# A change to a kernel

A Trainium2 kernel in raw Bass. Each change is traced through the code before it is run; then its result is given, and at the end why.

## The inputs

From the reference program:

~~~python
D_MODEL = 2048
BATCH = 1
SEQ = 256
DEPTH = 2
CHUNK = 64
Q_BLOCK = 128
N_A = DEPTH // 2
N_B = DEPTH - N_A
PLE_DIM = 256
RMS_EPS = 1e-6
NEG_INF = -1e30
SB_HEAD_DIM = 128
SB_HEADS = D_MODEL // SB_HEAD_DIM
SB_WIDTH = SB_HEADS * SB_HEAD_DIM
QK_NOPE_DIM = 128
QK_ROPE_DIM = 64
V_HEAD_DIM = 128
MLA_HEADS = D_MODEL // V_HEAD_DIM
Q_LORA_RANK = D_MODEL // 4
KV_LORA_RANK = D_MODEL // 4
MLA_WIDTH = MLA_HEADS * V_HEAD_DIM
QK_HEAD_DIM = QK_NOPE_DIM + QK_ROPE_DIM
ROPE_THETA = 10000.0
DEPTH_2 = 1
N_META = 16
MIX_WIDTH = D_MODEL
GLA_WIDTH = MIX_WIDTH // 2
POOL_WIDTH = MIX_WIDTH - GLA_WIDTH
GLA_HEADS = 4
GLA_DV = GLA_WIDTH // GLA_HEADS
GLA_DK = GLA_DV // 2
GLA_KW = GLA_HEADS * GLA_DK
GATE_RANK = 16
GATE_TAU = 16.0
POOL_WINDOWS = (2, 4, 8, 16)
POOL_GROUPS = len(POOL_WINDOWS)
POOL_GC = POOL_WIDTH // POOL_GROUPS
D_FF = 4 * D_MODEL
EPS = 1e-6
D_IN = 2 * GLA_KW + 2 * GLA_WIDTH + GATE_RANK + POOL_WIDTH
_drawn_inputs = setup_inputs
def setup_inputs(seed=0):
    out = dict(first_inputs(seed))
    for name, value in second_inputs(seed + 1).items():
        if name != "x":
            out[name + "_2"] = value
    return out
def setup_inputs(seed=0):
    import zlib
    import numpy as np
    out = dict(_drawn_inputs(seed))
    spreads = {}
    factors = {'norm1_w_2': 5.315,
     'gate_b_2': 6.104,
     'gla_norm_w_2': 8.0,
     'norm2_w_2': 14.298,
     'final_norm_w_2': 7.708,
     'pool_scale_2': 3.217}
    for name, (base, spread) in spreads.items():
        noise = np.random.default_rng([zlib.crc32(name.encode()), seed]).standard_normal(out[name].shape)
        drawn = base * np.exp(spread * noise) if base else spread * noise
        out[name] = __import__('jax').numpy.asarray(drawn.astype(out[name].dtype))
    for name, factor in factors.items():
        out[name] = (out[name] * factor).astype(out[name].dtype)
    return out
~~~

## The kernel

This version passes the check below. Parts that the changes do not touch are left out, as marked.

~~~python
from contextlib import ExitStack
import numpy as np
import concourse.bass as bass
from concourse import mybir
F32 = mybir.dt.float32
F32R = mybir.dt.float32r
ALU = mybir.AluOpType
ACT = mybir.ActivationFunctionType
AX = mybir.AxisListType.X
P = 128
SEQ = 256
TT = SEQ // P
D = 2048
KT = D // P
CH = 512
# ... lines 16 to 20 left out
HD = 128
ROPE = 64
LORA = 512
LK = LORA // P
QHEAD = HD + ROPE
CHUNK = 64
META = 16
GLA_H = 4
DK = 128
DV = 256
GKW = GLA_H * DK
GRANK = 16
TAU = 16.0
WINDOWS = (2, 4, 8, 16)
PGC = 256
DFF = 4 * D
# ... lines 37 to 43 stand in the diff
KVC = (LORA + ROPE) // 2
PUC = (352, 344, 344)
RING = 4
class Stage:
    def __init__(self, name, weight, chunks, units, kt, cols):
        self.name, self.weight, self.chunks, self.units, self.kt, self.cols = name, weight, chunks, units, kt, cols
        self.u0 = self.c0 = 0
def plan():
    deep = KT // 2
    st = [
        Stage("qk", "w_in_a", 8, deep, 2, CH), Stage("v", "w_in_a", 4, deep, 2, CH),
        Stage("g", "w_in_a", 4, deep, 2, CH), Stage("out_a", "w_out_a", 4, deep, 2, CH),
        Stage("ple0", "w_ple_proj", 4, 1, 2, CH), Stage("gate0", "w_ple_gate", 4, deep, 2, CH),
        Stage("ckv", "w_dkv", 2, deep, 2, KVC),
        Stage("cq", "w_in_b", 1, deep, 2, CH), Stage("uk", "w_uk", 4, 2, 2, CH), Stage("uv", "w_uv", 4, 2, 2, CH),
        Stage("uq", "w_uq", 1, 2, 2, 2 * QHEAD), Stage("attb", None, 11, 46, 2, CH),
        Stage("out_b", "w_out_b", 4, deep, 2, CH), Stage("ple1", "w_ple_proj", 4, 1, 2, CH),
# ... lines 61 to 70 left out
        s.u0, s.c0 = u, c
# ... lines 72 to 74 left out
def join(*hooks):
    return {u: [f for h in hooks for f in h.get(u, [])] for u in sorted({u for h in hooks for u in h})}
# ... lines 77 to 108 left out
def build(nc, w, const, out):
    S, units = plan()
    table, where = constants()
    ctx = ExitStack()
    with ctx:
# ... lines 114 to 121 left out
        KB = 1024
# ... lines 123 to 126 left out
        nat = sb("nat", [P, TT, D], F32, region(16 * KB))
# ... lines 128 to 131 left out
        ahi = sb("ahi", [P, KT, SEQ], F32R, r0)
        alo = sb("alo", [P, KT, SEQ], F32R, r0 + 16 * KB)
        bhi = sb("bhi", [P, KT, SEQ], F32R, r1)
        blo = sb("blo", [P, KT, SEQ], F32R, r1 + 16 * KB)
        stg = sb("stg", [P, 2, TT, CH], F32, stg_at)
        gains = sb("gains", [P, D], F32, r3)
# ... lines 138 to 141 left out
        gcol = sb("gcol", [P, P], F32, region(512))
        st_at = region(1024)
        ssq = sb("ssq", [P, TT, 4], F32, st_at)
        ssum = sb("ssum", [P, 8], F32, st_at + 64)
        root = sb("root", [P, 8], F32, st_at + 128)
        rs = sb("rs", [P, 8, 8], F32, st_at + 192)
# ... lines 148 to 156 left out
        pp = sb("pp", [P, TT, D], F32, r2)
# ... lines 158 to 169 left out
        turn = sb("turn", [P, TT, 2, ROPE // 2], F32, r4 + 9 * KB)
# ... lines 171 to 199 left out
        acc = [[ctx.enter_context(nc.psum_tensor(f"acc{p}{t}", [P, CH], F32)) for t in range(TT)] for p in range(2)]
        tp = [ctx.enter_context(nc.psum_tensor(f"tp{p}", [P, CH], F32)) for p in range(2)]
        xb = [ctx.enter_context(nc.psum_tensor(f"xb{p}", [P, CH], F32)) for p in range(2)]
# ... lines 203 to 206 left out
        GC = {"pre0": 0, "pre1": 16, "kv": 32, "norm1": 48, "norm2": 64, "kvl": 80, "ql": 84, "gla": 88, "pool": 90}
        RS = {"pre0": 0, "post": 1, "pre1": 2, "kvl": 3, "ql": 4, "norm1": 5, "norm2": 0, "final": 1}
        sems = {}
        def sem(name):
            if name not in sems:
                sems[name] = ctx.enter_context(nc.semaphore(name))
            return sems[name]
        raw_full = [sem(f"raw_full{i}") for i in range(RING)]
        hi_done, lo_done = sem("hi_done"), sem("lo_done")
        unit_used = sem("unit_used")
# ... lines 217 to 224 stand in the diff
        whole = ("gcol", "qk", "kr", "uk", "uq", "glr", "kinv", "qdec")
        BATCH, n_all, n_split = {}, 0, 0
        for name, fs in order:
            for f in range(fs) if isinstance(fs, int) else fs:
                BATCH[name, f] = (n_all, n_split)
                n_all += 1
                n_split += 0 if name in whole else 1
        def shape_of(u):
            s = max((s for s in S.values() if s.u0 <= u), key=lambda s: s.u0)
            if s.name == "attb":
                c, k = (u - s.u0) // 6, (u - s.u0) % 6
                return s.kt, 2 * QHEAD if slot_units(c)[k][0] else CH
            return s.kt, s.cols
# ... lines 238 to 241 left out
        def unit_source(s, j, uu):
# ... lines 243 to 255 left out
            col = base + j * s.cols
            return t[row:row + s.kt * P, bass.ds(col, s.cols)].rearrange("(k p) n -> p k n", p=P)
# ... lines 258 to 263 left out
        def _(sp):
            def load(s, j, uu, r=0):
                u = s.u0 + j * s.units + uu if isinstance(j, int) else s.u0 + uu
                if u >= RING or not isinstance(r, int):
                    sp.wait_ge(lo_done, u - RING + 1 + r)
                dst = raw[:, u % RING, 0:s.kt * s.cols].rearrange("p (k n) -> p k n", k=s.kt)
                sp.dma_start(dst, unit_source(s, j, uu)).then_inc(raw_full[u % RING], 16)
# ... lines 271 to 275 left out
            sp.dma_start(tab[:, 0:P], const[:, 0:P]).then_inc(sem("ident_in"), 16)
# ... lines 277 to 279 left out
            for name, i, key, n in rows:
                src = w[name] if i is None else w[name][i]
                sp.dma_start(gains[GC[key]:GC[key] + n, 0:P], src.rearrange("(a b) -> a b", b=P)).then_inc(sem("gain_rows_in"), 16)
            s = S["qk"]
            for uu in range(s.units):
                if uu < NCH:
                    c = slice(uu * CH, (uu + 1) * CH)
                    sp.dma_start(x[:, :, c], x_rows(w["x"][0])[:, :, c]).then_inc(sem(f"x_in{uu}"), 16)
                if uu == NCH:
                    for l in range(2):
                        sp.dma_start(psrc[:, l], x_rows(w["p"][l, 0])).then_inc(sem(f"p_in{l}"), 16)
                load(s, 0, uu)
            sp.dma_start(tab[:, P:], const[:, P:]).then_inc(sem("tab_in"), 16)
            s = S["qk"]
            with sp.Fori(1, s.chunks) as j:
# ... lines 295 to 299 left out
            sp.wait_ge(sem("attA_o"), HEADS // 2)
            sp.dma_start(gains[:, :], w["norm_post"][0:1, :].to_broadcast((P, D))).then_inc(sem("post_in0"), 16)
            stage("out_a", 1)
            for name in ("ple0", "gate0", "ckv", "cq", "uk", "uv", "uq"):
                stage(name)
            u = S["attb"].u0
            for c in range(SLOTS):
                for query, uu in slot_units(c):
                    sp.wait_ge(lo_done, u - RING + 1)
                    if query:
                        src = w["w_uq"][0, uu * 2 * P:(uu + 1) * 2 * P, (c + 1) * 2 * QHEAD:(c + 2) * 2 * QHEAD]
                    else:
                        src = w["w_in_b"][0, uu * 2 * P:(uu + 1) * 2 * P, LORA + c // 2 * CH:LORA + (c // 2 + 1) * CH]
                    cols = 2 * QHEAD if query else CH
                    sp.dma_start(raw[:, u % RING, 0:2 * cols].rearrange("p (k n) -> p k n", k=2),
                                 src.rearrange("(k p) n -> p k n", p=P)).then_inc(raw_full[u % RING], 16)
                    u += 1
            stage("out_b", 0, 1)
            sp.wait_ge(sem("attB_o"), HEADS // 2)
            sp.dma_start(gains[:, :], w["norm_post"][1:2, :].to_broadcast((P, D))).then_inc(sem("post_in1"), 16)
# ... lines 320 to 326 stand in the diff
            sp.wait_ge(x_done, 16)
            sp.dma_start(gw2[0:GRANK, :], w["gate_w2_2"][0]).then_inc(sem("gate_in"), 16)
            sp.dma_start(brow[0:1, :], w["gate_b_2"]).then_inc(sem("gate_in2"), 16)
            for name in ("pu0", "pu1", "q2", "pu2", "v2", "r2", "pool"):
                stage(name)
            sp.wait_ge(sem("gla_rs"), 1)
            sp.dma_start(gains[:, :], w["final_norm_w_2"].rearrange("(a b) -> a b", a=1).to_broadcast((P, D))).then_inc(sem("final_in"), 16)
            stage("out2")
            for b in range(DFF // D):
                stage(f"up{b}")
                stage(f"down{b}")
            for j in range(NCH):
                sp.wait_ge(sem("final_y"), TT * (j + 1))
                c = slice(j * CH, (j + 1) * CH)
                sp.dma_start(x_rows(out[0])[:, :, c], nat[:, :, c]).then_inc(sem("stored"), 16)
            sp.wait_ge(sem("stored"), 16 * NCH)
        @block.tensor
        def _(pe):
            b = [0]
            def product(s, j, hi, lo, r=0, rc=0, hooks={}, need=None, banks=None, meta=False, behind=1, before=None, free=None):
                u, c = s.u0 + j * s.units, s.c0 + j
                bank = banks or acc[c % 2]
                if free:
                    free()
                elif c >= 2:
                    pe.wait_ge(evac_act, c - behind + rc)
                    pe.wait_ge(evac_dve, c - behind + rc)
                if before:
                    before()
                for uu in range(s.units):
                    for hook in hooks.get(uu, []):
                        hook()
                    if need:
                        pe.wait_ge(tp_done, BATCH[need, uu][0] + 1)
                    unit(u + uu, bank, hi, lo, uu * s.kt, s.kt, s.cols, uu == 0, uu == s.units - 1, r, xb[c % 2] if meta else None)
# ... lines 362 to 392 left out
            def ready(name, f):
# ... lines 394 to 396 left out
                elif name in X_DONE:
                    pe.wait_ge(x_done, X_DONE[name] + j + 1)
                elif name == "mixed":
                    evacuated(S["r2"].c0 + j if f < 4 else S["pool"].c0 + j - 2)
                elif name == "x5":
                    pe.wait_ge(evac_dve, S["out2"].c0 + j + 1)
                else:
                    evacuated(S["g"].c0 + j if name == "ogA" else gate_chunk_at(j))
            def turn(name, f):
                ready(name, f)
                assert BATCH[name, f][0] == b[0], (name, f)
                pair(x if name.startswith("x") else nat, f)
            def turns(name, plan):
                return {uu: [lambda f=f: turn(name, f) for f in fs] for uu, fs in plan.items()}
# ... lines 411 to 418 left out
            def evacuated(c, r=0):
                pe.wait_ge(evac_act, c + 1 + r)
                pe.wait_ge(evac_dve, c + 1 + r)
# ... lines 422 to 461 left out
            def values(c):
                pe.wait_ge(sem("attA_w"), c + 1)
                if c % 2 == 0:
                    pe.wait_ge(evac_act, S["v"].c0 + c // 2 + 1)
                    pe.wait_ge(evac_dve, S["v"].c0 + c // 2 + 1)
                for i in range(2):
                    h, o, w_ = 2 * c + i, tp[0][:, i * SEQ:(i + 1) * SEQ], zA[:, c % 2, i, :]
                    v = slice(h * HD, (h + 1) * HD)
# ... lines 470 to 483 left out
            for j in range(1, 4):
                product(S["v"], j, ahi, alo, hooks=attention_of(j - 1))
            for j in range(4):
                hooks = attention_of(3 + j)
                if j == 3:
                    hooks = join(hooks, {5: [lambda: pe.wait_ge(sem("attA_o"), HEADS // 2)]}, turns("ogA", OG_EARLY))
                product(S["g"], j, ahi, alo, hooks=hooks)
            def turn_meta():
                pe.wait_ge(sem("meta_in"), 16)
                batch([(metax[0:META, k * P:(k + 1) * P], META, k * META) for k in range(KT)])
            def post(layer, y, x1, x2):
                ab = "ab"[layer]
                def gates_out():
                    pe.wait_ge(evac_act, gate_chunk_at(3) + 1)
                for j in range(4):
# ... lines 499 to 514 stand in the diff
                batch([(roped[:, t, :], P, t * P) for t in range(TT)])
            product(S["cq"], 0, ahi, alo, need="x2b", hooks=join(turns_staged("ckv", {4: [0], 5: [1]}, c + 1, c), {7: [turn_k_rope]}))
            pe.wait_ge(tp_done, b[0])
            s = S["uk"]
            for j in range(4):
                product(s, j, kvhi, kvlo)
                if j:
                    for f in (2 * j - 2, 2 * j - 1):
                        turn_part("uk", f, s.c0 + j - 1)
                if j == 0:
                    for f in range(2):
                        turn_part("cq", f, S["cq"].c0)
            s = S["uv"]
            for j in range(4):
                product(s, j, kvhi, kvlo)
# ... lines 530 to 538 left out
            def scores(c):
# ... lines 540 to 542 left out
                for i in range(2):
                    h = 2 * c + i
                    for o, qt, n in ((0, 0, P), (P, 1, SEQ)):
                        q = slice(qt * P, (qt + 1) * P)
                        pe.matmul(xb[i][:, o:o + n], qn[:, c % 2, i, q], knT[:, h, 0:n], start=True, stop=False)
                        mm = pe.matmul(xb[i][:, o:o + n], qr[:, c % 2, q], krT[:, i, 0:n], start=False, stop=True)
# ... lines 549 to 555 left out
            def outputs(c):
                pe.wait_ge(sem("attB_pt"), 2 * c + 2)
                for i in range(2):
                    o, cols = acc[0][0][:, i * SEQ:(i + 1) * SEQ], slice((2 * c + i) * HD, (2 * c + i + 1) * HD)
# ... lines 560 to 569 left out
            for c in range(SLOTS):
                more = c + 1 < SLOTS
                for k, (query, uu) in enumerate(slot_units(c)):
                    if k == 0:
                        scores(c)
                        if c and c % 2 == 0:
                            pe.wait_ge(evac_act, gate_chunk_at(c // 2 - 1) + 1)
# ... lines 577 to 595 left out
            product(S["pu0"], 0, bhi, blo, meta=True, before=lambda: pe.wait_ge(sem("norm1_rs"), 1))
# ... lines 597 to 614 left out
            def sums_to_end():
# ... lines 616 to 619 left out
                pe.matmul(xb[0][0:META, :], const_of("gla_after")[0:META, 0:META], loggM[0:META, :], start=True, stop=True).then_inc(sem("G"), 1)
# ... lines 621 to 640 left out
            def head_in(h):
# ... lines 642 to 657 left out
                pe.matmul(xb[1][:, DV:2 * DV], kendM[0:META, dk], vM[0:META, dv], start=True, stop=True).then_inc(sem("gla_ds"), 1)
# ... lines 659 to 691 left out
            for j in range(2):
                u, c = s.u0 + j, s.c0 + j
                pe.wait_ge(evac_act, c - 1)
                pe.wait_ge(evac_dve, c - 1)
                pe.wait_ge(lo_done, u + 1)
                for g in range(2):
                    for t in range(TT):
                        for k in range(2):
                            ct, tok = 4 * j + 2 * g + k, slice(t * P, (t + 1) * P)
                            o = acc[c % 2][t][:, g * PGC:(g + 1) * PGC]
                            cols = slice((2 * g + k) * PGC, (2 * g + k + 1) * PGC)
# ... lines 703 to 720 left out
        def _(act):
            ptr = [0]
            def split_to(target, r=0):
                for u in range(ptr[0], target):
                    kt, cols = shape_of(u)
# ... lines 726 to 729 left out
                    act.activation(whi[:, u % RING, 0:n], raw[:, u % RING, 0:n], ACT.Copy).then_inc(hi_done, 1)
                ptr[0] = max(ptr[0], target)
            def along(s, j, hooks={}, r=0):
                for uu in range(s.units):
                    split_to(min(s.u0 + j * s.units + uu + 4, units), r)
                    for hook in hooks.get(uu, []):
                        hook()
            def his(name, dst, gain, plan):
                return {uu: [lambda f=f: hi_batch(name, f, dst, gain) for f in fs] for uu, fs in plan.items()}
# ... lines 739 to 748 left out
            def ended(s, j, r=0):
                act.wait_ge(unit_used, s.u0 + (j + 1) * s.units + r)
            def hi_batch(name, f, dst, gain=None, at=None):
                n, k = BATCH[name, f][0], f if at is None else at
                act.wait_ge(tp_full, n + 1)
                src = tp[n % 2][:, :].rearrange("p (i t) -> p i t", i=2)
                if gain is None:
                    m = act.activation(dst[:, 2 * k:2 * k + 2, :], src, ACT.Copy)
                else:
                    for i in range(2):
                        m = act.activation(dst[:, 2 * k + i, :], src[:, i, :], ACT.Copy, scale=gcol[:, gain + 2 * k + i:gain + 2 * k + i + 1])
                m.then_inc(tp_hi, 1)
            def squares(norm, j, src, junk=None):
                for t in range(TT):
                    n = sq[0]
                    sq[0] += 1
                    if n >= 2:
                        act.wait_ge(sem("squares"), n if junk else n - 1)
                    act.activation((junk or xb[n % 2])[:, 0:CH], src[:, t, j * CH:(j + 1) * CH], ACT.Square,
                                   accum_out=ssq[:, t, j:j + 1]).then_inc(sem("squares"), 1)
            sq = [0]
            def sqrt_of(norm, n=TT, width=D):
                act.wait_ge(sem(f"{norm}_ssum"), 1)
                act.activation(root[:, 0:n], ssum[:, 0:n], ACT.Sqrt, scale=1.0 / width, bias=eps_col).then_inc(sem(f"{norm}_root"), 1)
            eps_col = eps[:, 0:1]
# ... lines 774 to 782 left out
            for uu in range(1, s.units):
                if uu < 6:
                    hi_batch("x0", uu + 2, ahi, GC["pre0"])
                else:
                    n = BATCH["p", uu - 6][0]
                    act.wait_ge(tp_full, n + 1)
                    act.activation(phi[:, uu - 6], tp[n % 2][:, :].rearrange("p (i t) -> p i t", i=2), ACT.Copy).then_inc(tp_hi, 1)
# ... lines 790 to 795 left out
            def qk_chunk(q, i=None):
# ... lines 797 to 799 left out
                scaled(stg[:, q % 2, 0, :], acc[q % 2][0][:, :], "pre0", 0).then_inc(evac_act, 1)
# ... lines 801 to 836 left out
            for j in range(4):
                along(s, j, attention_of(j - 1) if j else {})
                ended(s, j)
                scaled(vA[:, 0, j * CH:(j + 1) * CH], acc[(s.c0 + j) % 2][0][:, :], "pre0", 0).then_inc(evac_act, 1)
            def silu_out(bank, par, norm):
                for t in range(TT):
                    m = act.activation(stg[:, par, t, :], bank[t][:, :], ACT.Silu, scale=rs[:, RS[norm], t:t + 1])
                m.then_inc(evac_act, 1)
            s = S["g"]
            for j in range(4):
                along(s, j, join(attention_of(3 + j), his("ogA", bhi, None, OG_EARLY) if j == 3 else {}))
                ended(s, j)
                if j >= 2:
                    act.wait_ge(evac_dve, s.c0 + j - 1)
                silu_out(acc[(s.c0 + j) % 2], (s.c0 + j) % 2, "pre0")
            def meta_in():
                act.wait_ge(sem("meta_in"), 16)
                for i in range(4):
                    n = sq[0]
                    sq[0] += 1
                    act.wait_ge(sem("squares"), n - 1)
                    act.activation(xb[n % 2][0:META, 0:CH], metax[0:META, i * CH:(i + 1) * CH], ACT.Square,
                                   accum_out=ssqM[0:META, i:i + 1]).then_inc(sem("squares"), 1)
                act.wait_ge(sem("meta_zero"), 1)
                act.wait_ge(sem("meta_scaled"), 1)
                act.activation(metaT[:, :, 0:META], scaledM[:, :, :], ACT.Copy).then_inc(tp_hi, 1)
            def meta_root():
                act.wait_ge(sem("metan_ssum"), 1)
                act.activation(rootM[0:META, :], ssumM[0:META, :], ACT.Sqrt, scale=1.0 / D, bias=eps[0:META, 0:1]).then_inc(sem("metan_root"), 1)
            def post(layer, y, x1, x2, gain, norms):
                s = S[f"out_{'ab'[layer]}"]
                for j in range(4):
# ... lines 869 to 887 stand in the diff
                    def last_squares(j=j):
                        act.wait_ge(x_done, 8 * layer + 4 + j)
                        squares(norms, j - 1, x)
                    hooks = join({4: [last_squares]}, his(x2, bhi, gain, ALONG[j])) if j else his(x1, ahi, None, SPREAD)
                    along(s, j, join(hooks, {6: [meta_in], 7: [meta_root]}) if layer and j == 3 else hooks)
                    ended(s, j)
                    for t in range(TT):
                        m = act.activation(stg[:, p, t, :], acc[p][t][:, :], ACT.Sigmoid)
                    m.then_inc(evac_act, 1)
            def x_norm(layer, norms, junk=None):
                act.wait_ge(x_done, 8 * layer + 8)
                squares(norms, 3, x, junk)
                sqrt_of(norms)
            post(0, "ogA", "x1", "x2a", GC["kv"], "pre1")
            def latent_norm(c, p, norm):
                act.wait_ge(evac_act, c + 1)
                act.wait_ge(evac_dve, c + 1)
                squares(norm, 0, stg[:, p])
# ... lines 906 to 916 stand in the diff
                m = scaled(kraw[:, 0, i, :], acc[1 - p][0][:, CH - KVC:KVC], "pre1", 0)
            m.then_inc(evac_act, 1)
            latent_norm(s.c0 + 1, p, "kvl")
            s = S["cq"]
            p = s.c0 % 2
            along(s, 0, his("ckv", kvhi, GC["kvl"], {4: [0], 5: [1]}))
            ended(s, 0)
            scaled(stg[:, p, 0, :], acc[p][0][:, :], "pre1", 0).then_inc(evac_act, 1)
            latent_norm(s.c0, p, "ql")
            act.wait_ge(sem("kvl_rs"), 1)
            s = S["uk"]
            for j in range(4):
                p = (s.c0 + j) % 2
                along(s, j)
                ended(s, j)
                scaled(stg[:, p, 0, :], acc[p][0][:, :], "kvl", 0).then_inc(evac_act, 1)
                if j == 0:
                    for f in range(2):
                        hi_batch("cq", f, cqhi, GC["ql"])
            s = S["uv"]
            for j in range(4):
                p = (s.c0 + j) % 2
                along(s, j)
                ended(s, j)
                scaled(vB[:, 0, j * CH:(j + 1) * CH], acc[p][0][:, :], "kvl", 0).then_inc(evac_act, 1)
            act.wait_ge(sem("ql_rs"), 1)
            def queries_out(j):
                if j >= 2:
                    act.wait_ge(sem("q_roped"), j - 1)
                scaled(stg[:, j % 2, 0, 0:2 * QHEAD], acc[0][0][:, 0:2 * QHEAD], "ql", 0).then_inc(evac_act, 1)
            along(S["uq"], 0)
            ended(S["uq"], 0)
            queries_out(0)
            u = S["attb"].u0
            for c in range(SLOTS):
                for query, uu in slot_units(c):
                    if uu % 4 == 3:
                        if c:
                            act.wait_ge(sem("attB_out"), c)
                        for i in range(2):
                            act.wait_ge(sem("attB_t"), 2 * c + i + 1)
                            act.activation(pB[:, i, :], acc[0][i][:, 0:3 * P], ACT.Copy).then_inc(sem("attB_pt"), 1)
                    split_to(u + 4)
                    u += 1
                    if not query and uu % 4 == 0:
                        for i in range(2):
                            act.wait_ge(sem("attB_mx"), 2 * c + i + 1)
                            act.activation(sB[:, i, 0:P], sB[:, i, 0:P], ACT.Exp, bias=mx[:, i, 0:1], accum_out=den[:, c % 2, 2 * i:2 * i + 1])
                            act.activation(sB[:, i, P:3 * P], sB[:, i, P:3 * P], ACT.Exp, bias=mx[:, i, 1:2],
                                           accum_out=den[:, c % 2, 2 * i + 1:2 * i + 2]).then_inc(sem("attB_p"), 1)
# ... lines 967 to 977 left out
            def plain(name, j, dst, hooks={}):
# ... lines 979 to 981 left out
                scaled(dst, acc[(s.c0 + j) % 2][0][:, 0:s.cols], "norm1", 0).then_inc(evac_act, 1)
# ... lines 983 to 991 left out
            scaled(nat[:, 0, PU0], acc[s.c0 % 2][0][:, GRANK:PUC[0]], "norm1", 0).then_inc(evac_act, 1)
            other = xb[(S["pu1"].c0 + 1) % 2]
            soft = [stg[:, 1, t, :] for t in range(TT)] + [msc[0:META, :]]
            def gate_abs():
                act.wait_ge(evac_dve, S["pu0"].c0 + 1)
# ... lines 997 to 1008 left out
            def exps_from_start():
                for t in range(TT):
# ... lines 1011 to 1013 left out
                    act.activation(nat[:, t, 0:CH], tp[t][:, :], ACT.Exp, scale=-1.0 / TAU).then_inc(sem("eG"), 1)
            def exps_to_end():
                for t in range(TT):
                    act.wait_ge(sem("G"), 3 + t)
                    act.activation(nat[:, t, CH:2 * CH], tp[t][:, :], ACT.Exp, scale=1.0 / TAU).then_inc(sem("eG"), 1)
                act.wait_ge(sem("G"), 5)
                act.activation(oneM[0:META, :], xb[0][0:META, :], ACT.Exp, scale=1.0 / TAU).then_inc(sem("eG"), 1)
            def decays():
                act.wait_ge(sem("G"), 6)
                act.activation(decay[:, :, :], xb[1][:, 0:4 * GLA_H].rearrange("p (h n) -> p h n", h=GLA_H), ACT.Exp, scale=1.0 / TAU).then_inc(sem("decay"), 1)
# ... lines 1024 to 1027 left out
            def head_out(h):
                act.wait_ge(sem("gla_out"), h + 1)
                act.activation(nat[:, :, h * DV:(h + 1) * DV], tp[1][:, :].rearrange("p (t d) -> p t d", t=TT), ACT.Copy).then_inc(sem("gla_o"), 1)
                if h == 0:
                    act.wait_ge(evac_dve, S["v2"].c0 + 2)
                act.wait_ge(sem("gla_o"), h + 1)
                for t in range(TT):
                    n = sq[0]
                    sq[0] += 1
                    act.wait_ge(sem("squares"), n)
                    act.activation(msc[:, 0:DV], nat[:, t, h * DV:(h + 1) * DV], ACT.Square,
                                   accum_out=ssum[:, t * GLA_H + h:t * GLA_H + h + 1]).then_inc(sem("squares"), 1)
            def heads_root():
                act.wait_ge(sem("squares"), sq[0])
                act.activation(root[:, :], ssum[:, :], ACT.Sqrt, scale=1.0 / DV, bias=eps_col).then_inc(sem("gla_root"), 1)
            s = S["r2"]
            for j in range(2):
# ... lines 1045 to 1050 left out
                m.then_inc(evac_act, 1)
            s = S["pool"]
            for j in range(2):
# ... lines 1054 to 1056 left out
                act.activation(nat[:, 0, (2 + j) * CH:(3 + j) * CH], acc[c % 2][0][:, :], ACT.Copy).then_inc(evac_act, 1)
            for f in (2, 3):
                hi_mixed(f)
            def added(s, j):
# ... lines 1061 to 1063 left out
                act.activation(stg[:, p, 0, :], acc[p][0][:, :], ACT.Copy).then_inc(evac_act, 1)
            s = S["out2"]
            for j in range(4):
                def last_squares(j=j):
                    act.wait_ge(evac_dve, s.c0 + j)
# ... lines 1069 to 1071 left out
            def x5_norm():
                act.wait_ge(evac_dve, S["out2"].c0 + 4)
                squares("norm2", 3, x)
                sqrt_of("norm2")
            for q in range(DFF // D):
                s = S[f"up{q}"]
                for j in range(4):
# ... lines 1079 to 1085 left out
                    act.activation(stg[:, p, 0, :], acc[p][0][:, :], ACT.Relu, scale=rs[:, RS["norm2"], 0:1]).then_inc(sem("relu"), 1)
                    act.wait_ge(sem("relu"), n + 1)
                    act.activation(stg[:, p, 0, :], stg[:, p, 0, :], ACT.Square).then_inc(evac_act, 1)
                for j in range(4):
                    along(S[f"down{q}"], j, his(f"mlp{q}", ahi, None, LAST) if j == 0 else {})
                    added(S[f"down{q}"], j)
                    if q == DFF // D - 1:
                        act.wait_ge(evac_dve, S[f"down{q}"].c0 + j + 1)
# ... lines 1094 to 1096 left out
        def _(dve):
            ptr = [0]
            def split_to(target, r=0):
                for u in range(ptr[0], target):
                    kt, cols = shape_of(u)
# ... lines 1102 to 1106 left out
            def along(s, j, hooks={}, r=0):
                for uu in range(s.units):
                    split_to(min(s.u0 + j * s.units + uu + 4, units), r)
                    for hook in hooks.get(uu, []):
                        hook()
            def los(name, hi, lo, gain, plan):
                return {uu: [lambda f=f: lo_batch(name, f, hi, lo, gain) for f in fs] for uu, fs in plan.items()}
            def copies(name, dst, plan):
                return {uu: [lambda f=f: copy_batch(name, f, dst[:, 2 * f:2 * f + 2, :]) for f in fs] for uu, fs in plan.items()}
            def ended(s, j, r=0):
                dve.wait_ge(unit_used, s.u0 + (j + 1) * s.units + r)
            def bank(n):
                return tp[n % 2][:, :].rearrange("p (i t) -> p i t", i=2)
            def lo_batch(name, f, hi, lo, gain=None):
                n, k = BATCH[name, f]
                dve.wait_ge(tp_hi, k + 1)
                tiles = slice(2 * f, 2 * f + 2)
                if gain is None:
                    m = dve.tensor_tensor(lo[:, tiles, :], bank(n), hi[:, tiles, :].bitcast(F32), ALU.subtract)
                else:
                    for i in range(2):
                        g = gain(f, i) if callable(gain) else gain + 2 * f + i
                        m = dve.scalar_tensor_tensor(out=lo[:, 2 * f + i, :], in0=bank(n)[:, i, :], scalar=gcol[:, g:g + 1],
                                                     in1=hi[:, 2 * f + i, :].bitcast(F32), op0=ALU.mult, op1=ALU.subtract)
                m.then_inc(tp_done, 1)
# ... lines 1132 to 1137 left out
            def sum_squares(norm, squares_done, quarters=4):
                dve.wait_ge(sem("squares"), squares_done)
                dve.tensor_reduce(ssum[:, 0:TT], ssq[:, :, 0:quarters], AX, ALU.add).then_inc(sem(f"{norm}_ssum"), 1)
            def inverse_root(norm):
                dve.wait_ge(sem(f"{norm}_root"), 1)
                dve.reciprocal(rs[:, RS[norm.rstrip("01") if norm.startswith("post") else norm], 0:TT], root[:, 0:TT]).then_inc(sem(f"{norm}_rs"), 1)
            sq = [0]
            def norm_of(norm, n=8, quarters=4):
                sq[0] += n
                sum_squares(norm, sq[0], quarters)
                inverse_root(norm)
# ... lines 1149 to 1151 left out
            dve.tensor_copy(gcol[:, 0:98], tp[n % 2][:, 0:98]).then_inc(tp_done, 1)
# ... lines 1153 to 1168 left out
            def qk_chunk(q, i=None):
# ... lines 1170 to 1177 left out
                scaled(stg[:, q % 2, 1, :], acc[q % 2][1][:, :], "pre0", 1).then_inc(evac_dve, 1)
# ... lines 1179 to 1185 left out
            def softplus(c):
                dve.wait_ge(sem("attA_t"), 2 * (c + 1))
                dve.scalar_tensor_tensor(out=tA[:, :, :], in0=zA[:, c % 2], scalar=0.0, in1=tA[:, :, :], op0=ALU.max,
                                         op1=ALU.add).then_inc(sem("attA_m"), 1)
# ... lines 1190 to 1210 left out
            for j in range(4):
                along(s, j, attention_of(j - 1) if j else copies("qk", qkT, {4: [14, 15]}))
                ended(s, j)
                scaled(vA[:, 1, j * CH:(j + 1) * CH], acc[(s.c0 + j) % 2][1][:, :], "pre0", 1).then_inc(evac_dve, 1)
            def gated(c, p, j, outputs_done, n):
                dve.wait_ge(evac_act, c + 1)
                dve.wait_ge(outputs_done, n)
                cols = slice(j * CH, (j + 1) * CH)
                dve.tensor_tensor(nat[:, :, cols], nat[:, :, cols], stg[:, p, :, :], ALU.mult).then_inc(evac_dve, 1)
            s = S["g"]
            for j in range(4):
                along(s, j, join(attention_of(3 + j), los("ogA", bhi, blo, None, OG_EARLY) if j == 3 else {}))
                gated(s.c0 + j, (s.c0 + j) % 2, j, sem("attA_o"), 2 * (j + 1))
            rsM = rs[0:META, 7, 0:1]
            def meta_in():
                n, k = BATCH["meta", 0]
                dve.wait_ge(tp_full, n + 1)
                dve.tensor_tensor(scaledM[:, :, :], tp[n % 2][:, 0:KT * META].rearrange("p (k m) -> p k m", m=META),
                                  gcol[:, GC["norm1"]:GC["norm1"] + KT][:, :, None].to_broadcast((P, KT, META)), ALU.mult).then_inc(sem("meta_scaled"), 1)
                dve.wait_ge(tp_hi, k + 1)
                dve.tensor_tensor(metaT[:, :, 32:32 + META], scaledM[:, :, :], metaT[:, :, 0:META].bitcast(F32), ALU.subtract).then_inc(tp_done, 1)
                sq[0] += 4
                dve.wait_ge(sem("squares"), sq[0] + 6)
                dve.tensor_reduce(ssumM[0:META, :], ssqM[0:META, :], AX, ALU.add).then_inc(sem("metan_ssum"), 1)
            def meta_rs():
                dve.wait_ge(sem("metan_root"), 1)
                dve.reciprocal(rsM, rootM[0:META, :]).then_inc(sem("metan_rs"), 1)
            def post(layer, y, x1, x2, gain, norms):
                s = S[f"out_{'ab'[layer]}"]
                for j in range(4):
# ... lines 1241 to 1267 stand in the diff
                    hooks = los(x2, bhi, blo, gain, ALONG[j]) if j else los(x1, ahi, alo, None, SPREAD)
                    along(s, j, join(hooks, {6: [meta_in], 7: [meta_rs]}) if layer and j == 3 else hooks)
                    dve.wait_ge(evac_act, c + 1)
                    cols = slice(j * CH, (j + 1) * CH)
                    dve.tensor_tensor(pp[:, :, cols], pp[:, :, cols], stg[:, p, :, :], ALU.mult).then_inc(evac_dve, 1)
                    dve.wait_ge(evac_dve, c + 1)
                    dve.tensor_tensor(x[:, :, cols], x[:, :, cols], pp[:, :, cols], ALU.add).then_inc(x_done, 1)
# ... lines 1275 to 1285 stand in the diff
                m = scaled(kraw[:, 1, i, :], acc[1 - p][1][:, CH - KVC:KVC], "pre1", 1)
            m.then_inc(evac_dve, 1)
            norm_of("kvl", 2, 1)
            s = S["cq"]
            p = s.c0 % 2
            n = BATCH["kr", 0][0]
            def k_rope_out():
                dve.wait_ge(tp_full, n + 1)
                dve.wait_ge(sem("kr_zero"), 1)
                dve.tensor_copy(krT[0:ROPE, 0, :], tp[n % 2][0:ROPE, 0:SEQ])
                dve.tensor_copy(krT[ROPE:P, 1, :], tp[n % 2][ROPE:P, 0:SEQ]).then_inc(tp_done, 1)
            along(s, 0, join(los("ckv", kvhi, kvlo, GC["kvl"], {4: [0], 5: [1]}), {7: [k_rope_out]}))
            ended(s, 0)
            scaled(stg[:, p, 1, :], acc[p][1][:, :], "pre1", 1).then_inc(evac_dve, 1)
            norm_of("ql", 2, 1)
            s = S["uk"]
            for j in range(4):
                p = (s.c0 + j) % 2
                along(s, j)
                ended(s, j)
                scaled(stg[:, p, 1, :], acc[p][1][:, :], "kvl", 1).then_inc(evac_dve, 1)
# ... lines 1307 to 1309 left out
                if j == 0:
                    for f in range(2):
                        lo_batch("cq", f, cqhi, cqlo, GC["ql"])
            s = S["uv"]
            for j in range(4):
                p = (s.c0 + j) % 2
                along(s, j)
                ended(s, j)
                scaled(vB[:, 1, j * CH:(j + 1) * CH], acc[p][1][:, :], "kvl", 1).then_inc(evac_dve, 1)
# ... lines 1319 to 1321 left out
            def queries_out(j):
                if j >= 2:
                    dve.wait_ge(sem("q_roped"), j - 1)
                scaled(stg[:, j % 2, 1, 0:2 * QHEAD], acc[0][1][:, 0:2 * QHEAD], "ql", 1).then_inc(evac_dve, 1)
# ... lines 1326 to 1329 left out
            def scores_out(c):
                for i in range(2):
# ... lines 1332 to 1335 left out
                    dve.scalar_tensor_tensor(out=sB[:, i, :], in0=xb[i][:, 0:3 * P], scalar=QHEAD ** -0.5, in1=const_of("chunk_neg"),
                                             op0=ALU.mult, op1=ALU.add).then_inc(sem("attB_m"), 1)
                    dve.wait_ge(sem("attB_m"), h + 1)
                    dve.tensor_reduce(mx[:, i, 0:1], sB[:, i, 0:P], AX, ALU.max, negate=True)
                    dve.tensor_reduce(mx[:, i, 1:2], sB[:, i, P:3 * P], AX, ALU.max, negate=True).then_inc(sem("attB_mx"), 1)
            def outputs_over_sums(c):
# ... lines 1342 to 1344 left out
                dve.tensor_tensor(nat[:, :, c * 2 * HD:(c + 1) * 2 * HD].rearrange("p t (i d) -> p i t d", i=2),
                                  acc[0][0][:, :].rearrange("p (i t d) -> p i t d", i=2, t=TT),
                                  rden[:, c % 2, :].rearrange("p (i t) -> p i t", i=2)[:, :, :, None].to_broadcast((P, 2, TT, HD)),
                                  ALU.mult).then_inc(sem("attB_o"), 1)
# ... lines 1349 to 1378 left out
            def plain(name, j, dst, meta=None, hooks={}):
# ... lines 1380 to 1384 left out
                if meta is not None:
# ... lines 1386 to 1388 left out
                    if k:
                        dve.wait_ge(evac_dve, c)
                    dve.tensor_copy(tmp, xb[c % 2][32:32 + META, 0:s.cols]).then_inc(sem("meta_step"), 1)
                    dve.wait_ge(sem("meta_step"), 2 * k + 1)
                    dve.tensor_tensor(tmp, xb[c % 2][0:META, 0:s.cols], tmp, ALU.add).then_inc(sem("meta_step"), 1)
                    dve.wait_ge(sem("meta_step"), 2 * k + 2)
                    m = dve.tensor_scalar(meta, tmp, rsM, None, ALU.mult)
                m.then_inc(evac_dve, 1)
# ... lines 1397 to 1410 left out
            dve.wait_ge(evac_dve, s.c0)
            dve.tensor_copy(tmp, xb[s.c0 % 2][32:32 + META, 0:PUC[0]]).then_inc(sem("meta_step"), 1)
            dve.wait_ge(sem("meta_step"), 2 * k + 1)
            dve.tensor_tensor(tmp, xb[s.c0 % 2][0:META, 0:PUC[0]], tmp, ALU.add).then_inc(sem("meta_step"), 1)
            dve.wait_ge(sem("meta_step"), 2 * k + 2)
            dve.tensor_scalar(glrM[0:META, 0:GRANK], tmp[:, 0:GRANK], rsM, None, ALU.mult)
            dve.tensor_scalar(puM[0:META, 0:PUC[0] - GRANK], tmp[:, GRANK:PUC[0]], rsM, None, ALU.mult).then_inc(evac_dve, 1)
# ... lines 1418 to 1429 left out
            def keys_from_start():
                dve.wait_ge(sem("eG"), 4)
                dve.tensor_tensor(nat[:, :, 0:CH], nat[:, :, 0:CH], kend[:, :, :], ALU.mult).then_inc(sem("kinv"), 1)
            def keys_to_end():
                dve.wait_ge(sem("eG"), 7)
                dve.tensor_tensor(kend[:, :, :], kend[:, :, :], nat[:, :, CH:2 * CH], ALU.mult).then_inc(sem("kend"), 1)
                dve.tensor_tensor(kendM[0:META, :], kendM[0:META, :], oneM[0:META, :], ALU.mult).then_inc(sem("kend"), 1)
            def pooled_in(name, at, hooks):
# ... lines 1438 to 1444 left out
                dve.tensor_copy(dst, src[32:32 + META, 0:s.cols]).then_inc(sem("meta_step"), 1)
                dve.wait_ge(sem("meta_step"), 2 * k + 1)
                dve.tensor_tensor(dst, src[0:META, 0:s.cols], dst, ALU.add).then_inc(sem("meta_step"), 1)
                dve.wait_ge(sem("meta_step"), 2 * k + 2)
                dve.tensor_scalar(dst, dst, rsM, None, ALU.mult).then_inc(evac_dve, 1)
            pooled_in("pu1", PU1, {2: [latents_out]})
            plain("q2", 0, stg[:, 0, 1, :], None, {0: [log_gates], 4: [keys_from_start], 7: [keys_to_end]})
            def queries_from_start():
                dve.wait_ge(evac_act, S["q2"].c0 + 1)
                dve.wait_ge(evac_dve, S["q2"].c0 + 1)
                dve.scalar_tensor_tensor(out=stg[:, 0, :, :], in0=stg[:, 0, :, :], scalar=DK ** -0.5, in1=stg[:, 1, :, :],
                                         op0=ALU.mult, op1=ALU.mult).then_inc(sem("qdec"), 1)
# ... lines 1457 to 1467 left out
            def head_in(h):
# ... lines 1469 to 1476 left out
                dve.tensor_copy(st[:, 0, :], xb[1][:, DV:2 * DV]).then_inc(sem("gla_step"), 1)
# ... lines 1478 to 1510 left out
            def added(s, j):
# ... lines 1512 to 1514 left out
                x0, x1 = (x[:, t, j * CH:(j + 1) * CH] for t in range(TT))
# ... lines 1516 to 1625 left out
~~~

## The check

Each version is built for the chip and then run in the instruction-level simulator with its race detector on. The run must end, and the outputs must be finite and agree with the reference within bounds. A version can fail by a data race, a semaphore race, a deadlock, NaN or inf, wrong values, a read of memory that it has not written, or a refusal by the build. The simulator fills memory that was never written with NaN and refuses most reads of bytes that still belong to an earlier tile.

## Change 1, to the kernel above

~~~diff
--- before.py
+++ after.py
@@ -37,7 +37,7 @@
 LAST = {3: [6], 4: [7]}
 SPREAD = {1: [3], 2: [4], 3: [5], 4: [6], 5: [7]}
 OG_EARLY, OG_LATE = {5: [0], 6: [1], 7: [2]}, {0: [3], 1: [4], 2: [5], 3: [6], 4: [7]}
-LATE_B = {0: [4], 1: [5], 2: [6], 3: [7]}
+EACH = {f: [f] for f in range(8)}
 MIXED_LATE = {1: [4], 2: [5], 3: [6], 4: [7]}
 ALONG = {1: {4: [0], 5: [1]}, 2: {4: [2], 5: [3]}, 3: {4: [4], 5: [5]}}
 UNIT = 1024
@@ -217,8 +217,7 @@
         evac_act, evac_dve = sem("evac_act"), sem("evac_dve")
         tp_full, tp_hi, tp_done = sem("tp_full"), sem("tp_hi"), sem("tp_done")
         x_done = sem("x_done")
-        order = [("gcol", 1), ("x0", 8), ("p", 2), ("qk", 16), ("ogA", 8), ("x1", 8), ("x2a", [0, 1, 2, 3, 4, 5]),
-                 ("x2b", [0, 1, 2, 3]), ("x2a", [6, 7]), ("x2b", [4, 5, 6, 7]), ("ckv", 2), ("kr", 1),
+        order = [("gcol", 1), ("x0", 8), ("p", 2), ("qk", 16), ("ogA", 8), ("x1", 8), ("x2a", 8), ("x2b", 8), ("ckv", 2), ("kr", 1),
                  ("cq", 2), ("uk", 8), ("uq", 16), ("ogB", 8), ("x3", 8), ("x4", [0, 1, 2, 3, 4, 5]), ("meta", 1),
                  ("x4", [6, 7]), ("glr", 1), ("kinv", 2),
                  ("qdec", 2), ("pool", 4), ("mixed", 8), ("x5", 8)] + [(f"mlp{q}", 8) for q in range(DFF // D)]
@@ -320,7 +319,7 @@
             stage("out_b", 1)
             stage("ple1")
             stage("gate1", 0, 1)
-            sp.wait_ge(sem("post1_y"), 8)
+            sp.wait_ge(evac_dve, S["out_b"].c0 + 4)
             sp.dma_start(metax[0:META, :], w["meta_tokens_2"]).then_inc(sem("meta_in"), 16)
             stage("gate1", 1)
             stage("k2")
@@ -499,16 +498,16 @@
                     product(S[f"out_{ab}"], j, bhi, blo, need=y if j == 0 else None, free=gates_out if layer and j == 0 else None, hooks=turns(y, OG_LATE if layer == 0 else SPREAD) if j == 0 else {})
                 for j in range(4):
                     product(S[f"ple{layer}"], j, phi[:, layer], plo[:, layer])
-                for f in range(3):
-                    turn(x1, f)
+                    if j:
+                        turn(x1, j - 1)
                 for j in range(4):
                     hooks = turns(x2, ALONG[j]) if j else turns(x1, SPREAD)
                     if layer and j == 3:
                         hooks = join(hooks, {6: [turn_meta]})
                     product(S[f"gate{layer}"], j, ahi, alo, need=x1 if j == 0 else None, hooks=hooks)
             post(0, "ogA", "x1", "x2a")
-            product(S["ckv"], 0, bhi, blo, need="x2a", hooks=join(turns("x2b", {0: [0, 1], 1: [2, 3]}), turns("x2a", {4: [6], 5: [7]})))
-            product(S["ckv"], 1, bhi, blo, hooks=turns("x2b", LATE_B))
+            product(S["ckv"], 0, bhi, blo, need="x2a", hooks=turns("x2a", LAST))
+            product(S["ckv"], 1, bhi, blo, hooks=turns("x2b", EACH))
             c = S["ckv"].c0
             def turn_k_rope():
                 pe.wait_ge(sem("k_roped"), 1)
@@ -869,19 +868,27 @@
                     p = (s.c0 + j) % 2
                     along(s, j, his(y, bhi, None, OG_LATE if layer == 0 else SPREAD) if j == 0 else {})
                     ended(s, j)
-                    act.activation(nat[:, 0, j * CH:(j + 1) * CH], acc[p][0][:, :], ACT.Copy).then_inc(evac_act, 1)
-                    act.wait_ge(evac_act, s.c0 + j + 1)
-                    act.wait_ge(evac_dve, s.c0 + j + 1)
-                    squares("post", j, nat)
+                    act.wait_ge(sem("squares"), sq[0])
+                    if j:
+                        act.wait_ge(evac_act, s.c0 + j)
+                    for t in range(TT):
+                        m = act.activation(xb[t][:, 0:CH], acc[p][t][:, :], ACT.Square, accum_out=ssq[:, t, j:j + 1])
+                    m.then_inc(evac_act, 1)
+                    if j == 2:
+                        act.activation(root[:, TT:TT + 1], eps_col, ACT.Sqrt).then_inc(sem("sqrt_ready"), 1)
+                act.wait_ge(sem("sqrt_ready"), layer + 1)
+                act.wait_ge(evac_act, s.c0 + 4)
                 sqrt_of(f"post{layer}")
                 s = S[f"ple{layer}"]
                 for j in range(4):
                     p = (s.c0 + j) % 2
                     split_to(s.u0 + j + 4)
+                    if j:
+                        hi_batch(x1, j - 1, ahi)
                     ended(s, j)
-                    act.activation(pp[:, 0, j * CH:(j + 1) * CH], acc[p][0][:, :], ACT.Copy).then_inc(evac_act, 1)
-                for f in range(3):
-                    hi_batch(x1, f, ahi)
+                    for t in range(TT):
+                        m = act.activation(pp[:, t, j * CH:(j + 1) * CH], acc[p][t][:, :], ACT.Copy)
+                    m.then_inc(evac_act, 1)
                 s = S[f"gate{layer}"]
                 for j in range(4):
                     c, p = s.c0 + j, (s.c0 + j) % 2
@@ -906,11 +913,11 @@
                 sqrt_of(norm, width=LORA)
             s = S["ckv"]
             p = s.c0 % 2
-            along(s, 0, join(his("x2b", ahi, GC["pre1"], {0: [0, 1], 1: [2, 3]}), his("x2a", bhi, GC["kv"], {4: [6], 5: [7]}), {5: [lambda: x_norm(0, "pre1")]}))
+            along(s, 0, join(his("x2a", bhi, GC["kv"], LAST), {5: [lambda: x_norm(0, "pre1")]}))
             act.wait_ge(sem("pre1_rs"), 1)
             ended(s, 0)
             scaled(stg[:, p, 0, 0:KVC], acc[p][0][:, 0:KVC], "pre1", 0).then_inc(evac_act, 1)
-            along(s, 1, his("x2b", ahi, GC["pre1"], LATE_B))
+            along(s, 1, his("x2b", ahi, GC["pre1"], EACH))
             ended(s, 1)
             scaled(stg[:, p, 0, KVC:CH], acc[1 - p][0][:, 0:CH - KVC], "pre1", 0)
             for i in range(2):
@@ -1241,27 +1248,25 @@
                     p = (s.c0 + j) % 2
                     along(s, j, los(y, bhi, blo, None, OG_LATE if layer == 0 else SPREAD) if j == 0 else {})
                     ended(s, j)
-                    dve.tensor_copy(nat[:, 1, j * CH:(j + 1) * CH], acc[p][1][:, :]).then_inc(evac_dve, 1)
-                norm_of(f"post{layer}")
+                    if j == 0:
+                        dve.wait_ge(sem(f"post_in{layer}"), 16)
+                    for t in range(TT):
+                        m = dve.tensor_tensor(nat[:, t, j * CH:(j + 1) * CH], acc[p][t][:, :], gains[:, j * CH:(j + 1) * CH], ALU.mult)
+                    m.then_inc(evac_dve, 1)
+                dve.wait_ge(evac_act, s.c0 + 4)
+                dve.tensor_reduce(ssum[:, 0:TT], ssq[:, :, 0:4], AX, ALU.add).then_inc(sem(f"post{layer}_ssum"), 1)
+                inverse_root(f"post{layer}")
+                dve.wait_ge(evac_dve, s.c0 + 4)
                 dve.wait_ge(sem(f"post{layer}_rs"), 1)
-                dve.wait_ge(sem(f"post_in{layer}"), 16)
                 s = S[f"ple{layer}"]
                 for j in range(4):
-                    p = (s.c0 + j) % 2
+                    cols = slice(j * CH, (j + 1) * CH)
+                    for t, done in enumerate((evac_dve, x_done)):
+                        dve.scalar_tensor_tensor(out=x[:, t, cols], in0=nat[:, t, cols], scalar=rs[:, RS["post"], t:t + 1],
+                                                 in1=x[:, t, cols], op0=ALU.mult, op1=ALU.add).then_inc(done, 1)
+                    if j >= 1:
+                        lo_batch(x1, j - 1, ahi, alo)
                     split_to(s.u0 + j + 4)
-                    ended(s, j)
-                    dve.tensor_copy(pp[:, 1, j * CH:(j + 1) * CH], acc[p][1][:, :]).then_inc(evac_dve, 1)
-                    for t in range(TT):
-                        yq = nat[:, t, j * CH:(j + 1) * CH]
-                        dve.scalar_tensor_tensor(out=yq, in0=yq, scalar=rs[:, RS["post"], t:t + 1], in1=gains[:, j * CH:(j + 1) * CH],
-                                                 op0=ALU.mult, op1=ALU.mult).then_inc(sem(f"post{layer}_y"), 1)
-                    for t in range(TT):
-                        xq = x[:, t, j * CH:(j + 1) * CH]
-                        dve.wait_ge(sem(f"post{layer}_y"), TT * j + t + 1)
-                        m = dve.tensor_tensor(xq, xq, nat[:, t, j * CH:(j + 1) * CH], ALU.add)
-                    m.then_inc(x_done, 1)
-                for f in range(3):
-                    lo_batch(x1, f, ahi, alo)
                 s = S[f"gate{layer}"]
                 for j in range(4):
                     c, p = s.c0 + j, (s.c0 + j) % 2
@@ -1275,11 +1280,11 @@
             post(0, "ogA", "x1", "x2a", GC["kv"], "pre1")
             s = S["ckv"]
             p = s.c0 % 2
-            along(s, 0, join(los("x2b", ahi, alo, GC["pre1"], {0: [0, 1], 1: [2, 3]}), los("x2a", bhi, blo, GC["kv"], {4: [6], 5: [7]}), {5: [lambda: norm_of("pre1")]}))
+            along(s, 0, join(los("x2a", bhi, blo, GC["kv"], LAST), {5: [lambda: norm_of("pre1")]}))
             dve.wait_ge(sem("pre1_rs"), 1)
             ended(s, 0)
             scaled(stg[:, p, 1, 0:KVC], acc[p][1][:, 0:KVC], "pre1", 1).then_inc(evac_dve, 1)
-            along(s, 1, los("x2b", ahi, alo, GC["pre1"], LATE_B))
+            along(s, 1, los("x2b", ahi, alo, GC["pre1"], EACH))
             ended(s, 1)
             scaled(stg[:, p, 1, KVC:CH], acc[1 - p][1][:, 0:CH - KVC], "pre1", 1)
             for i in range(2):
~~~

### Trace

1. The diff, hunk by hunk.
 - Constants: `LATE_B` goes, `EACH = {f: [f]}` comes.
 - `order`: x2a 8, then x2b 8, no longer interleaved.
 - SP: the metax load waits `evac_dve >= S["out_b"].c0 + 4` instead of `post1_y >= 8`.
 - PE: x1 batches 0..2 move between the ple products. ckv 0 turns x2a by `LAST`, ckv 1 turns x2b by `EACH`.
 - ACT, out stages: squares of both `acc[p][t]` go into `xb[t]`, sums into `ssq`; a `root[:, 2:3]` write signals `sqrt_ready`. Ple: ACT copies both halves into `pp`.
 - ACT, ckv: new plans.
 - DVE, out stages: both `acc[p][t]` times `gains` into `nat`. Ple: `x += nat * rs`, with `evac_dve` for t=0 and `x_done` for t=1.
 - DVE, ckv: new plans.

2. Batch order. Do the turns agree with `BATCH`? PE issues x1 f=0,1,2 after ple j=1,2,3, then `SPREAD` 3..7, x2a 0..5 by `ALONG`, x2a 6,7 at ckv 0 units 3 and 4, and x2b 0..7 at ckv 1. That is the new `order`. ACT and DVE use the same plans. Product ckv 0 needs x2a 6 at uu=6, turned at uu=3. Product cq needs x2b, all turned in ckv 1. Closed.

3. Ple deadlock? PE runs product0, product1, turn0, product2, turn1, product3, turn2. ACT j=1 runs `hi_batch(x1, 0)`, then `ended`, then the copy. turn0 follows product1, whose accumulator gate is `evac_act >= c-1 = s.c0`, already met by the out stage. Product2 needs `evac_act >= s.c0 + 1`, given by ACT j=0. Product3 needs `s.c0 + 2`, given by the j=1 copy, which precedes `hi_batch(x1, 1)`.
 DVE j=0 updates x and splits to u0+4, covering all four ple units. At j=1 it increments `evac_dve` to s.c0+2 before lo batch 0, so product3's DVE gate is met too. ACT's target at j=3 includes unit u0+6, four slots after u0+2, which product2 has used by then. No cycle.

4. ckv deadlock? At ckv 0 uu=3, ACT splits through unit 6, whose slot was unit 2's; PE has used units 0..2 before its hook. x2a 6 and 7 read x chunk 3, finished by the last DVE add of gate0, which depends only on that gate's sigmoid. ckv 1 at uu=7 follows the same pattern: slot of unit 6, used before turn 7. x2b writes ahi only after gate0's products. Closed.

5. Accumulator reuse with DVE counts that no longer mean a read. Ple `evac_dve` increments once per j without touching acc, and ACT reads both banks. PE waits for `evac_act` and `evac_dve` at c-1. `m.then_inc(evac_act, 1)` follows the t=1 copy, so the ACT count protects both banks. The out stages read both banks on both engines, and each engine increments after t=1. No overwrite by PE.

6. Semaphore `squares`. Out stages used to add 8 on ACT and `norm_of` added 8 on DVE; both go. ACT's `sq[0]` is therefore still its own increment count, and DVE's `sum_squares` totals drop by the same 8 per layer. In `meta_in`, `sq[0] + 6` is the six gate squares for j=1..3 before the meta four, unchanged. Closed.

7. Values and same-engine order. Old: nat * rs * gain, plus x. New: acc * gain, then * rs, plus x; the squares are of raw acc. Equivalent. DVE waits `post_in` before reading gains, `evac_act >= s.c0 + 4` before reducing `ssq`, `evac_dve >= s.c0 + 4` before reading nat and `post_rs` before reading rs. ACT waits `evac_act >= s.c0 + j` before rewriting xb. The extra root column is waited on through `sqrt_ready >= layer + 1`, and DVE's `inverse_root` reads only `root[:, 0:TT]`. One PSUM and one SBUF input on the DVE multiply is legal.

8. nat and pp ownership. nat column j is overwritten after `ended(s, 0)` or later; all y transposes of nat occur in or before the first product, so they precede. pp's second half now comes from ACT; gate DVE reads it after `evac_act >= c + 1`, later than all ple copies. Closed.

9. Gains wait in the out stage. Can DVE's wait on `post_in` hang? SP loads only chunk 0, then waits for the attention-output count, then issues gains and chunk 1. Of SP's work, DVE's lookahead into chunk 1 needs only loads past that already satisfied count. No cycle.

10. metax load earlier? Its address is left out. SP has first issued gate1 chunk 0; unit 7 of it waits for lo-split G0+3+1. DVE's last ple split target is `s.u0 + 7`, reaching only gate unit 2, so unit 3 is split after the whole ple loop, and needs slot use by PE through ple. Hence SP is already behind all gains reads and ple products. Closed.

11. xb as junk. Could PE or DVE still use xb when ACT squares chunk 0? `ended(s, 0)` implies the y batches, which need gated attention outputs; in layer 1 it follows the last `attB_o`. Closed.

12. Simultaneous access to acc. ACT, after `ended(s, j)`, runs
 `act.activation(xb[t][:, 0:CH], acc[p][t][:, :], ACT.Square, ...)` for t=0, 1.
 DVE, after its own `ended(s, j)`, runs
 `dve.tensor_tensor(nat[:, t, ...], acc[p][t][:, :], gains[...], ALU.mult)` for t=0, 1.
 Is there a wait between them? Both `ended` calls wait on `unit_used >= s.u0 + (j+1)*8`, the same value. ACT's extra waits are on `squares` and on its own previous `evac_act`. DVE's only extra wait is `post_in` at j=0. Neither waits for the other's count of chunk j. So at j=0, j=2 and j=3 alike, both engines open `acc[p][0]` on all four quadrants as soon as PE finishes, and then both go to `acc[p][1]`.
 Each `acc` is [P, 512] F32, one full 2 KiB bank. The Trainium skill's page "PSUM — Partial Sum Buffer" says two engines on one bank and quadrant at once raise `PSUM_COLLISION`, reads against reads included, ScalarE with VectorE among the measured pairs, and that the readers mostly get wrong data. Before the change ACT read only `acc[p][0]` and DVE only `acc[p][1]`, so the banks were disjoint; the change removes that separation.
 Can differing start times save it? At j=0 a late gains load might delay DVE, but at j=1..3 nothing separates them. The ple stage is free of this, as only ACT reads acc there.

13. Weighing. Batch order, ring progress, norm counts, data ownership and the metax wait all close. What remains is the unordered ACT and DVE pair on each out-stage accumulator bank, first met at out_a chunk 0 and repeated each chunk. No write is involved, so a detector that pairs only writes with other accesses would let it through; that is the main doubt. On the bank rule, with PSUM bank conflicts counted by the check, the forecast is a race on the `acc` banks.

Verdict before the run: it fails with a data race (chance of passing: 45 in 100).

### Result

The version failed with a data race.

~~~text
PsumBankConflict: PSUM bank conflict (core 0): DVE READ(acc00) and the earlier Activation READ(acc00) both use PSUM bank 0, partitions 0-31, and nothing orders them: the earlier instruction is Activation instruction #235 and engine DVE is only synchronized with Activation instructions through #234.
Prior Instruction I-13048 : ACT Activation wait:S[squares]>=8 out=[dt.float32@xb0_set:[[512, 128], [1, 512]], dt.float32@ssq_64_set:[[8, 128], [1, 1]]] in=[dt.float32@acc00_set:[[512, 128], [1, 512]], 0, 1, 0] func=ActivationFunctionType.Square 
Current Instruction I-16047 : DVE TensorTensor wait:S[post_in0]>=16 out=[dt.float32@nat_53_set:[[4096, 128], [1, 512]]] in=[dt.float32@acc00_set:[[512, 128], [1, 512]], dt.float32@gains_59_set:[[2048, 128], [1, 512]]] op=AluOpType.mult 
~~~

## Trying a fix

Step 12 found this fault. Its pair is ACT's Square read of acc00 (I-13048, #235) and DVE's gains multiply (I-16047), on PSUM bank 0 at j=0 of out_a. DVE must wait for ACT's count of the same chunk, in both layers.

~~~diff
--- before.py
+++ after.py
@@ -1251,4 +1251,5 @@
                     if j == 0:
                         dve.wait_ge(sem(f"post_in{layer}"), 16)
+                    dve.wait_ge(evac_act, s.c0 + j + 1)
                     for t in range(TT):
                         m = dve.tensor_tensor(nat[:, t, j * CH:(j + 1) * CH], acc[p][t][:, :], gains[:, j * CH:(j + 1) * CH], ALU.mult)
~~~

ACT increments `evac_act` after its t=1 square, so the wait at s.c0 + j + 1 puts both DVE reads behind both ACT reads, for every chunk and layer. ACT's chunk j waits for no DVE multiply of that chunk, so no cycle arises, and PE still waits for both counts. The remaining risk is a second fault hidden by this one, likely in left-out regions behind `pp` or `metax`. Chance of passing: 83 in 100.

The patched version passed the check.

The pass confirms that the added wait removes the reported conflict without a deadlock. The patched version was not run on a chip. The patch cures the fault but adds more order than needed: DVE's read of `acc[p][0]` now also waits for ACT's square of `acc[p][1]`, so the two engines no longer overlap on different banks of one chunk. The same line serves both layers, and no other printed place needs mending.

## Why change 1 failed

The rule that decides the case comes from the message and from the Trainium skill's PSUM page: two engines on one bank and quadrant conflict, ScalarE and VectorE reads included. Before the change ACT read `acc[p][0]` and DVE read `acc[p][1]`, each tile a whole 2 KiB bank, so no order between them was needed. A chip would be harmed whenever the two reads overlap, with status 1004 and mostly wrong data in the readers.

The trace in hindsight. Step 12 decided it, and it holds.

Step 13 left as "the main doubt" that a detector pairing only writes with other accesses would let this through. The message settles that: it reports READ against READ.

Step 5 looked at the same double reads but tested only PE's overwrite; that part stands.

Step 10 leaves the address of metax open, since it is not printed, and its ordering claim rests partly on `split_to` lines that are left out. The patched version keeps the earlier metax load and passes.

To carry over. When a change makes ScalarE and VectorE access the same PSUM bank where each had banks of its own, look for a wait that orders their accesses wherever they share a bank and quadrant, since two reads collide there as well.
